# Multi-block sequence network ending in a 64-expert routed feed-forward stage

A Trainium2 kernel in Tile, and a series of changes to it. Each change is traced through the code, then its result is given.

`network` keeps the activations `X` in SBUF and runs the dense blocks inside the pools of `dense_pools`, then closes those pools and opens `moe_pools` for the expert stage. `router` normalises `X`, stores it as a high and low pair in `self.ht`, computes gate logits with `mm3` on the transposed copy `hT`, and writes `self.pos`, `self.wgt` and the overflow tables. `moe` takes the 64 experts in 32 pairs: `expert_block` gathers up to 64 tokens per expert with one-hot matmuls, streams six weight pieces per expert through the 14 `ew` slots on the sync queue, and scatters the weighted results into four PSUM accumulators. `moe_overflow` repeats the block in a runtime loop for experts with more than 64 tokens. The order between DMA queues and engines, and the reuse of slots, comes from dependencies that are tracked per tile.

## The inputs

The reference program's inputs, by name, type and shape:

~~~text
x: float32 [1, 256, 1024]
mem: float32 [1, 256, 1024]
norm_g: float32 [2, 6, 1024]
ssm_in_w: float32 [1, 1024, 5152]
ssm_conv_w: float32 [1, 4, 3072]
ssm_conv_b: float32 [1, 3072]
ssm_dt_bias: float32 [1, 32]
ssm_A_log: float32 [1, 32]
ssm_D: float32 [1, 32]
ssm_norm_g: float32 [1, 2048]
ssm_out_w: float32 [1, 2048, 1024]
cf_pw1_w: float32 [1, 1024, 2048]
cf_pw1_b: float32 [1, 2048]
cf_dw_w: float32 [1, 31, 1024]
cf_dw_b: float32 [1, 1024]
cf_ln_g: float32 [1, 1024]
cf_ln_b: float32 [1, 1024]
cf_pw2_w: float32 [1, 1024, 1024]
cf_pw2_b: float32 [1, 1024]
xa_mem_g: float32 [2, 1024]
xa_q_w: float32 [2, 1024, 1024]
xa_kv_w: float32 [2, 1024, 2048]
xa_o_w: float32 [2, 1024, 1024]
ffn_in_w: float32 [2, 1024, 5632]
ffn_conv_w: float32 [2, 3, 5632]
ffn_conv_b: float32 [2, 5632]
ffn_out_w: float32 [2, 2816, 1024]
p_2: float32 [2, 1, 256, 256]
positions_2: int32 [1, 256]
attn_norm_2: float32 [2, 1024]
ab_w_in_2: float32 [1, 1024, 3072]
ab_w_out_2: float32 [1, 1024, 1024]
diff_lam_q1_2: float32 [1, 4, 64]
diff_lam_k1_2: float32 [1, 4, 64]
diff_lam_q2_2: float32 [1, 4, 64]
diff_lam_k2_2: float32 [1, 4, 64]
diff_subln_2: float32 [1, 128]
moba_w_in_2: float32 [1, 1024, 3072]
moba_w_out_2: float32 [1, 1024, 1024]
mlp_norm_2: float32 [2, 1024]
w_ff1_2: float32 [2, 1024, 4096]
w_ff2_2: float32 [2, 4096, 1024]
ple_norm_2: float32 [2, 1024]
ple_gate_2: float32 [2, 1024, 1024]
ple_proj_2: float32 [2, 256, 1024]
final_norm_2: float32 [1024]
positions_3: int32 [1, 256]
attn_norm_w_3: float32 [1, 1024]
w_in_3: float32 [1, 1024, 6848]
hg_lower_bound_3: float32 [2, 1024]
hg_out_norm_w_3: float32 [1, 128]
mla_q_norm_w_3: float32 [1, 384]
mla_w_uq_3: float32 [1, 384, 1536]
mla_kv_norm_w_3: float32 [1, 256]
mla_w_ukv_3: float32 [1, 256, 2048]
w_branch_hgrn_3: float32 [1, 1024, 1024]
w_branch_mla_3: float32 [1, 1024, 1024]
w_out_3: float32 [1, 1024, 1024]
ffn_norm_w_3: float32 [1, 1024]
router_group_w_3: float32 [1, 1024, 8]
router_group_b_3: float32 [1, 8]
router_expert_w_3: float32 [1, 1024, 64]
router_expert_b_3: float32 [1, 64]
expert_w1_3: float32 [1, 64, 1024, 512]
expert_w3_3: float32 [1, 64, 1024, 512]
expert_w2_3: float32 [1, 64, 512, 1024]
final_norm_w_3: float32 [1024]
~~~

## The kernel

This version passes the check below. Parts that the changes do not touch are left out, as marked.

~~~python
import math
from contextlib import ExitStack
import numpy as np
import concourse.bass as bass
import concourse.tile as tile
from concourse import mybir
F32 = mybir.dt.float32
F32R = mybir.dt.float32r
BF16 = mybir.dt.bfloat16
I32 = mybir.dt.int32
U8 = mybir.dt.uint8
AF = mybir.ActivationFunctionType
OP = mybir.AluOpType
AX = mybir.AxisListType
PSUM = bass.MemoryType.PSUM
P = 128
T = 256
D = 1024
KD = 8
EPS = 1e-6
NEG = -30000.0
def phase(f):
    def g(self, *a, **kw):
        outer = self.sp
        with self.tc.tile_pool(name=self.nm(f.__name__), bufs=1, reuse_waits="tile") as sp:
            self.sp = sp
            r = f(self, *a, **kw)
        self.sp = outer
        return r
    return g
class Net:
    def __init__(self, tc, ctx, ins):
# ... lines 33 to 35 left out
        pool = lambda name, **kw: ctx.enter_context(tc.tile_pool(name=name, bufs=1, **kw))
# ... lines 37 to 41 left out
    def dense_pools(self, ctx):
        pool = lambda name: ctx.enter_context(self.tc.tile_pool(name=name, bufs=1))
        self.wp, self.bp, self.gp = pool("wp"), pool("bp"), pool("gp")
    def moe_pools(self, ctx):
        pool = lambda name: ctx.enter_context(self.tc.tile_pool(name=name, bufs=1, reuse_waits="tile"))
        self.ep, self.bp, self.gp = pool("ep"), pool("mb"), pool("mg")
        self.NBIG, self.NW4 = 2, 3
    def nm(self, s):
        self.uid += 1
        return f"{s}_{self.uid}"
    def const(self, shape, dt, name):
        return self.cp.tile(shape, dt, tag=name, name=name)
    def big(self, shape, dt=F32, name="b"):
        return self.bp.tile(shape, dt, tag="b", name=self.nm(name), bufs=self.NBIG)
    def small(self, shape, dt=F32, tag="s", bufs=2):
        return self.sp.tile(shape, dt, tag=tag, name=self.nm(tag), bufs=bufs)
    def w4(self, shape, dt=F32):
        return self.gp.tile(shape, dt, tag="w4", name=self.nm("w4"), bufs=self.NW4)
    def w2(self, shape, dt=F32):
        return self.gp.tile(shape, dt, tag="w2", name=self.nm("w2"), bufs=self.NW2)
    def w1(self, shape, dt=F32):
        return self.gp.tile(shape, dt, tag="w1", name=self.nm("w1"), bufs=self.NW1)
    def tiny(self, n, tag="t", bufs=8):
        return self.gp.tile([P, n], F32, tag=f"{tag}{n}", name=self.nm(tag), bufs=bufs)
    def junk(self, n):
        return self.gp.tile([P, 512], BF16, tag="junk", name=self.nm("junk"), bufs=2)[:, :n]
    def psum(self, name="ps", tag="ps"):
        return self.pp.tile([P, 512], F32, tag=tag, name=self.nm(name), bufs=4)
    NBIG = 9
    NRAW = 3
    NHL = 3
# ... lines 73 to 75 left out
    def setup(self):
        nc = self.nc
        ones = self.ones = self.const([P, P], F32, "ones")
        nc.gpsimd.memset(ones, 1.0)
        def sel(name, dt, base, cm, step, op, fill_in, fill_out):
            t = self.const([P, P], F32, name + "_f")
            nc.gpsimd.memset(t, fill_in)
# ... lines 83 to 133 left out
    def col(self, name, i, n=1):
        t, off = self.cols[name]
        return t[:, off + i:off + i + n]
    def bcast(self, ap, n=D, tag="bc", bufs=2):
        t = self.w4([P, n]) if n == D else self.small([P, n], F32, tag, bufs)
        self.nc.scalar.dma_start(t, ap.partition_broadcast(P))
        return t
    def chunk(self, parts):
        nc = self.nc
        raw = self.wp.tile([P, 2048], F32, tag="raw", name=self.nm("raw"), bufs=self.NRAW)
        hi = self.wp.tile([P, 2048], F32R, tag="hi", name=self.nm("hi"), bufs=self.NHL)
        lo = self.wp.tile([P, 2048], F32R, tag="lo", name=self.nm("lo"), bufs=self.NHL)
# ... lines 146 to 156 left out
    def mm3(self, out, a, b, start, stop):
        nc = self.nc
        nc.tensor.matmul(out, a[0], b[0], start=start, stop=False)
        nc.tensor.matmul(out, a[0], b[1], start=False, stop=False)
        nc.tensor.matmul(out, a[1], b[0], start=False, stop=stop)
# ... lines 162 to 171 left out
    def col_chunk(self, xT, w, c0, by_tile=False, tag="ga"):
        views, = self.chunk([self.w_cols(w, c0, 256)])
        return self.gemm_b_chunk(xT, views, 8, 256, by_tile, tag)
    def w_cols(self, w, c0, n):
        return w[:, c0:c0 + n].rearrange("(k p) n -> p k n", p=P)
    def w_rows(self, w, k0, kn):
        return w[k0 * P:(k0 + kn) * P, :].rearrange("(k p) n -> p k n", p=P)
    def gemm_a_acc(self, acc, views, xT, xk, kn, first, last, tts=(0, 1)):
        hi, lo = views
        nh = len(acc[0])
# ... lines 182 to 188 left out
    def gemm_a(self, w, xT, K, after=None):
        acc = [[self.psum("acc", "ga") for _ in range(2)] for _ in range(2)]
        self.gemm_a_rows(acc, w, [(k, xT, k) for k in range(0, K, 2)])
        return acc
# ... lines 193 to 205 left out
    def gemm_a_cols(self, w, xT, K, c0, n, tag="ga"):
        kn = min(K, 2048 // n)
        acc = [[self.psum("ac", tag)] for _ in range(2)]
        for k in range(0, K, kn):
            views, = self.chunk([w[k * P:(k + kn) * P, c0:c0 + n].rearrange("(k p) n -> p k n", p=P)])
            self.gemm_a_acc(acc, views, xT, k, kn, k == 0, k + kn >= K)
        return [a[0] for a in acc]
    def split(self, src, hi, lo, scale=None):
        nc = self.nc
        if scale is None:
            nc.scalar.copy(hi, src)
            nc.vector.tensor_sub(lo, src, hi.bitcast(F32))
        else:
            nc.scalar.activation(hi, src, AF.Copy, scale=scale)
            nc.vector.scalar_tensor_tensor(out=lo, in0=src, scalar=scale, in1=hi.bitcast(F32),
                                           op0=OP.mult, op1=OP.subtract)
    def pair(self, name, kn=KD):
        n = kn // 8
        assert kn == 8
        return (self.big([P, kn, T], F32R, name + "h"), self.big([P, kn, T], F32R, name + "l"))
# ... lines 226 to 235 left out
    def normed_tile(self, X, tt, g, out=None):
        nc = self.nc
        parts = []
        for h in range(2):
            c = slice(h * 512, (h + 1) * 512)
            ss = self.tiny(1)
            if h == 0:
                nc.scalar.activation(self.junk(512), X[:, tt, c], AF.Square, scale=1.0 / 32, accum_out=ss)
            else:
                nc.vector.scalar_tensor_tensor(out=self.junk(512), in0=X[:, tt, c], scalar=1.0 / D, in1=X[:, tt, c],
                                               op0=OP.mult, op1=OP.mult, accum_out=ss)
            parts.append(ss)
        r = self.rstd(parts)
        xn = self.w4([P, D]) if out is None else out
        for h in range(2):
            c = slice(h * 512, (h + 1) * 512)
            nc.vector.scalar_tensor_tensor(out=xn[:, c], in0=X[:, tt, c], scalar=r, in1=g[:, c],
                                           op0=OP.mult, op1=OP.mult)
        return xn
    def norm_T(self, X, g_ap, finish=None):
        g = self.bcast(g_ap)
        dst = self.pair("xT")
        for tt in range(2):
            if finish is not None:
                finish(tt)
            self.tile_T(self.normed_tile(X, tt, g), 8, dst, tt)
        return dst
    def tile_T(self, x, kn, dst, tt, k0=0):
        nc = self.nc
        for k in range(0, kn, 4):
            w = min(4, kn - k)
            ps = self.psum("tp").rearrange("p (j t) -> p j t", t=P)
            for j in range(w):
                nc.tensor.transpose(ps[:, j], x[:, (k + j) * P:(k + j + 1) * P], self.ident)
            o = tuple(t[:, k0 + k:k0 + k + w, tt * P:(tt + 1) * P] for t in dst)
            self.split(ps[:, :w], *o)
# ... lines 272 to 308 left out
    def fill(self, n=99):
        for _ in range(min(n, len(self.fillers))):
            self.fillers.pop(0)()
    def mem_kv(self, i):
        nc = self.nc
        w = self.I["xa_kv_w"][i]
        st = {}
        def start():
            M = self.big([P, 2, D], F32, "mem")
            nc.scalar.dma_start(M, self.I["mem"][0].rearrange("(t p) d -> p t d", p=P))
            st["m"] = self.norm_T(M, self.I["xa_mem_g"][i])
            self.kv[i] = (self.big([P, 8, T], F32, "kT"), self.big([P, 2, D], F32, "v"))
        def keys(c):
            if c == 0:
                start()
            nc.vector.tensor_copy(self.kv[i][0][:, 2 * c:2 * c + 2], self.col_chunk(st["m"], w, c * 256, tag="ps"))
        def values(c):
            ps = self.gemm_a_cols(w, st["m"], 8, D + c * 256, 256, "ps")
            for tt in range(2):
                nc.scalar.copy(self.kv[i][1][:, tt, c * 256:(c + 1) * 256], ps[tt][:, :256])
        self.fillers += [lambda c=c: keys(c) for c in range(4)] + [lambda c=c: values(c) for c in range(4)]
    @phase
    def ssm(self, X):
# ... lines 332 to 380 left out
        Y = [self.big([P, 2, D], F32, "Y") for _ in range(2)]
        BC = self.big([P, 8, T], F32, "BC")
# ... lines 383 to 410 left out
        CB = self.w4([P, 2, 4, P])
# ... lines 412 to 418 left out
        for g in range(4):
# ... lines 420 to 425 left out
            for c in range(2):
                py = self.psum("y")
                for q in range(2):
                    pseg = self.psum("seg").rearrange("p (h i) -> p h i", i=P)
                    E = self.w2([P, 4, P])
# ... lines 431 to 460 left out
        def yT(k):
            t = tuple(self.w2([P, 2, T], F32R) for _ in range(2))
            return self.transposed([Y[k // 8][:, tt, (k % 8) * P:(k % 8 + 2) * P] for tt in range(2)], 2,
                                   lambda j: self.col("ssm_norm_g", k + j), t)
# ... lines 465 to 549 left out
    def ffn(self, acc, up, w, n):
        ready = {0: up(0)}
        def x(c):
            if c + 1 < n:
                ready[c + 1] = up(c + 1)
            return ready.pop(c)
        self.gemm_a_rows(acc, w, [(2 * c, lambda c=c: x(c), 0) for c in range(n)])
    @phase
    def conformer(self, X, finish):
# ... lines 559 to 562 left out
        U = self.big([P, 8, T], F32, "U")
# ... lines 564 to 573 left out
        NPE = 8
# ... lines 575 to 607 left out
        done = self.post_norm(m, I["norm_g"][1, 1], X)
        def last(tt):
            for h in range(2):
                nc.vector.tensor_add(m[tt][h], acc[tt][h], b[:, h * 512:(h + 1) * 512])
            done(tt)
        return last
    def rope_tables(self, pos, inv, nf, tag):
        nc = self.nc
        pi_ = self.const([P, 2], I32, tag + "_pi")
        nc.gpsimd.dma_start(pi_, pos[0].rearrange("(t p) -> p t", p=P))
        pf = self.const([P, 2], F32, tag + "_pf")
        nc.vector.tensor_copy(pf, pi_)
        iv = self.const([P, nf], F32, tag + "_iv")
        nc.gpsimd.dma_start(iv, inv.partition_broadcast(P))
        ang = self.const([P, 2, nf], F32, tag + "_ang")
        for tt in range(2):
            nc.vector.tensor_scalar_mul(ang[:, tt], iv, pf[:, tt:tt + 1])
        c1 = 6.28125
        c2 = float(np.float32(np.round((2 * math.pi - c1) * 2 ** 21) / 2 ** 21))
        c3 = 2 * math.pi - c1 - c2
        magic = 1.5 * 2 ** 23
        out = []
        for nm, sh in (("cos", 0.25), ("sin", 0.0)):
            n = self.const([P, 2, nf], F32, tag + nm + "n")
            r = self.const([P, 2, nf], F32, tag + nm)
            nc.vector.tensor_scalar(out=n, in0=ang, scalar1=1 / (2 * math.pi), scalar2=sh, op0=OP.mult, op1=OP.add)
            nc.vector.tensor_scalar_add(n, n, magic)
            nc.vector.tensor_scalar_add(n, n, -magic)
            src = ang
            for c in (c1, c2, c3):
                nc.vector.scalar_tensor_tensor(out=r, in0=n, scalar=-c, in1=src, op0=OP.mult, op1=OP.add)
                src = r
            if sh:
                nc.vector.tensor_scalar_add(r, r, math.pi / 2)
            nc.vector.tensor_scalar(out=r, in0=r, scalar1=3.1415925, scalar2=-3.1415925, op0=OP.min, op1=OP.max)
            nc.scalar.activation(r, r, AF.Sin)
            out.append(r)
        return out
# ... lines 646 to 660 left out
    def masks2(self):
        nc = self.nc
        def sel(name, dt, base, cm, step, op, fill_in, fill_out):
            t = self.small([P, P], F32, "selt", 1)
            nc.gpsimd.memset(t, fill_in)
            nc.gpsimd.affine_select(out=t, in_=t, compare_op=op, fill=fill_out, base=base,
                                    pattern=[[step, P]], channel_multiplier=cm)
            u = self.const([P, P], dt, name)
            nc.gpsimd.tensor_copy(u, t)
            return u
# ... lines 671 to 673 left out
        self.nones = self.const([P, P], F32, "nones")
        nc.gpsimd.memset(self.nones, -1.0)
    masks2 = phase(masks2)
    def a_cols_to(self, w, xT, K, c0, n, dst):
        for c in range(0, n, 512):
            ps = self.gemm_a_cols(w, xT, K, c0 + c, 512)
            for tt in range(2):
                self.nc.scalar.copy(dst[:, tt, c:c + 512], ps[tt])
    def tok_to_ch(self, x, nb, dst):
        for b in range(0, nb, 2):
            ps = self.psum("tc").rearrange("p (j t) -> p j t", t=T)
            for j in range(2):
                for tt in range(2):
                    self.nc.tensor.transpose(ps[:, j, tt * P:(tt + 1) * P], x[:, tt, (b + j) * P:(b + j + 1) * P],
                                             self.ident)
            self.nc.vector.tensor_copy(dst[:, b:b + 2], ps)
    def causal_probs(self, sc, scale):
# ... lines 691 to 693 left out
        for tt, (a, b) in enumerate(regions):
            nc.vector.reduce_max(m[:, tt:tt + 1], sc[:, a:b], axis=AX.X, negate=True)
        nm = self.small([P, 2], F32, "cnm", 4)
        nc.vector.tensor_scalar_mul(nm, m, scale)
        p = self.w2([P, 384])
        s = self.small([P, 2], F32, "csm", 4)
        for tt, (a, b) in enumerate(regions):
            nc.scalar.activation(p[:, a:b], sc[:, a:b], AF.Exp, bias=nm[:, tt:tt + 1], scale=scale,
                                 accum_out=s[:, tt:tt + 1])
        r = self.small([P, 2], F32, "crc", 4)
# ... lines 704 to 714 left out
    def probs_T(self, p):
        nc = self.nc
        ps = self.psum("pT")
        for a in range(3):
            nc.tensor.transpose(ps[:, a * P:(a + 1) * P], p[:, a * P:(a + 1) * P], self.ident)
        pT = self.w2([P, 384])
        nc.vector.tensor_copy(pT, ps[:, :384])
        return pT
    def causal_out_T(self, out, v, pT):
        nc = self.nc
        nc.tensor.matmul(out, v[:, 0], pT[:, 0:256], start=True, stop=False, skip_group_check=True)
        nc.tensor.matmul(out[:, 128:256], v[:, 1], pT[:, 256:384], start=False, stop=True, skip_group_check=True)
    @phase
    def even_mixer(self, X, finish):
# ... lines 729 to 751 left out
        V = self.big([P, 2, D], F32, "abv")
# ... lines 753 to 757 left out
        self.a_cols_to(w, xT, 8, 1024, 512, av)
        mT = self.pair("mT")
        for hp in range(4):
            o = self.psum("so")
# ... lines 762 to 812 left out
        for tt in range(2):
# ... lines 814 to 817 left out
            r = self.rstd([ss], 4)
            hv = lambda t: t.rearrange("p (h d) -> p h d", d=P)
            nc.vector.tensor_tensor(out=hv(ob[:, tt]), in0=hv(po[tt]), in1=r[:, :, None].to_broadcast([P, 4, P]),
                                    op=OP.mult)
        self.transposed([ob[:, 0], ob[:, 1]], 4, lambda k: gsub, mT, 4)
        acc = self.gemm_a(I["ab_w_out_2"][0], mT, 8)
        return self.add_acc(X, acc)
    def add_acc(self, X, acc):
        def finish(tt):
            for h in range(2):
                c = slice(h * 512, (h + 1) * 512)
                self.nc.vector.tensor_add(X[:, tt, c], acc[tt][h], X[:, tt, c])
        return finish
    @phase
    def odd_mixer(self, X, finish):
# ... lines 833 to 837 left out
        V = self.big([P, 2, D], F32, "mv")
        oT = self.pair("moT")
        def project(c):
            for dst, c0 in ((qT, 0), (kT, D)):
                t = self.w4([P, 2, 512])
                self.a_cols_to(w, xT, 8, c0 + c * 512, 512, t)
                for tt in range(2):
                    self.rope(t[:, tt].rearrange("p (h d) -> p h d", d=64), 8, 8, cos[:, tt], sin[:, tt])
                self.tok_to_ch(t, 4, dst[:, 4 * c:4 * c + 4])
            self.a_cols_to(w, xT, 8, 2 * D + c * 512, 512, V[:, :, c * 512:(c + 1) * 512])
# ... lines 848 to 868 left out
    def relu2_mlp(self, X, i, finish):
# ... lines 870 to 872 left out
        def up(c):
            ps = self.col_chunk(xT, I["w_ff1_2"][i], c * 256, c == 0, "ps")
            r = self.w2([P, 2, T])
            nc.scalar.activation(r, ps, AF.Relu)
            hid = tuple(self.w2([P, 2, T], F32R) for _ in range(2))
            s = self.w2([P, 2, T])
            nc.vector.tensor_mul(s, r, r)
# ... lines 880 to 884 left out
    def ple(self, X, i, finish):
# ... lines 886 to 888 left out
        nc.scalar.dma_start(pt, I["p_2"][i, 0].rearrange("(t p) d -> p t d", p=P))
        pT = tuple(self.w2([P, 2, T], F32R) for _ in range(2))
        self.transposed([pt[:, 0], pt[:, 1]], 2, None, pT)
        acc = [[self.psum("acc", "ga") for _ in range(2)] for _ in range(2)]
# ... lines 893 to 897 left out
        acc = self.gemm_a(I["ple_gate_2"][i], xT, 8)
        def last(tt):
            for h in range(2):
                c = slice(h * 512, (h + 1) * 512)
                g = self.w2([P, 512])
                nc.scalar.activation(g, acc[tt][h], AF.Sigmoid)
                nc.vector.tensor_mul(g, g, pp[:, tt, c])
                nc.vector.tensor_add(X[:, tt, c], X[:, tt, c], g)
        return last
    def final_norm(self, X, g_ap, finish=None):
        nc = self.nc
        g = self.bcast(g_ap)
        def last(tt):
            if finish is not None:
                finish(tt)
            self.normed_tile(X, tt, g, X[:, tt])
        return last
    def hgrn(self, xT, w, beside):
        nc, I = self.nc, self.I
        NH = 8
# ... lines 918 to 929 left out
        V = self.big([P, 2, D], F32, "hv")
# ... lines 931 to 948 left out
        Pm = [[self.w2([P, 4, P]) for _ in range(2)] for _ in range(2)]
        def products(kq_l, kq_r, m, hg, first=False):
            for tt in range(2):
                ps = self.psum("hp").rearrange("p (h t) -> p h t", t=P)
# ... lines 953 to 955 left out
                mask = self.hgmask[:, m:m + 1].to_broadcast([P, 4, P])
                if first:
                    nc.vector.memset(Pm[hg][tt], 0.0)
                nc.vector.copy_predicated(Pm[hg][tt], mask, ps)
        halves = lambda t, m: t.rearrange("p h (n a r) -> p (h n) a r", a=2, r=m)
        for hg in range(2):
            s = slice(hg * 4, hg * 4 + 4)
# ... lines 963 to 972 left out
            for lv, m in enumerate((32, 16, 8, 4, 2)):
                kq = self.w4([P, 4, T])
                o2, b2 = halves(kq, m), halves(b[:, s], m)
                n = o2.shape[1]
                ref = b2[:, :, 0, m - 1:m].to_broadcast([P, n, m])
                nc.gpsimd.tensor_sub(o2[:, :, 0], ref, b2[:, :, 0])
                nc.vector.tensor_sub(o2[:, :, 1], b2[:, :, 1], ref)
                nc.scalar.activation(kq, kq, AF.Exp)
                nc.gpsimd.tensor_mul(o2[:, :, 0], o2[:, :, 0], halves(k[:, s], m)[:, :, 0])
                nc.vector.tensor_mul(o2[:, :, 1], o2[:, :, 1], halves(q[:, s], m)[:, :, 1])
                products(kq, kq, lv, hg)
        G = beside()
# ... lines 985 to 988 left out
        for hg in range(2):
            s = slice(hg * 4, hg * 4 + 4)
            kd = self.w4([P, 4, T])
            v = lambda t: t.rearrange("p h (c r) -> p (h c) r", r=64)
            bb = v(b[:, s])
            nc.vector.tensor_sub(v(kd), bb[:, :, 63:64].to_broadcast([P, 16, 64]), bb)
# ... lines 995 to 1003 left out
        S = [self.w4([P, D]) for _ in range(3)]
        for c in range(3):
            r0, tt = (c % 2) * 64, c // 2
            for hg in range(2):
# ... lines 1008 to 1012 left out
                if c == 0:
                    nc.scalar.copy(S[0][:, hg * 512:(hg + 1) * 512], ps)
                else:
                    for h in range(4):
                        cc = slice((hg * 4 + h) * P, (hg * 4 + h + 1) * P)
# ... lines 1018 to 1020 left out
        O = kdT
        hv = lambda t: t.rearrange("p (h d) -> p h d", d=P)
        for tt in range(2):
            for hg in range(2):
# ... lines 1025 to 1042 left out
            nc.vector.tensor_mul(O[:, tt], O[:, tt], G[:, tt])
        return self.transposed([O[:, 0], O[:, 1]], 8, lambda k: self.col("hg_out_norm_w_3", 0), self.pair("oaT"))
    hgrn = phase(hgrn)
    @phase
    def mla(self, xT, w):
# ... lines 1048 to 1064 left out
        cT = {}
        for nm, c0, n, g in (("q", 0, 384, "mla_q_norm_w_3"), ("kv", 384, 256, "mla_kv_norm_w_3")):
            for tt in range(2):
                ss = self.tiny(1)
# ... lines 1069 to 1071 left out
                nc.vector.tensor_scalar_mul(v, v, r)
            cT[nm] = tuple((self.w4 if n > 256 else self.w2)([P, n // P, T], F32R) for _ in range(2))
            self.transposed([cc[0][:, c0:c0 + n], cc[1][:, c0:c0 + n]], n // P, lambda k, g=g: self.col(g, k), cT[nm])
        qn, kn, V = (self.big([P, 8, T], F32, n) for n in ("qn", "kn", "mlv"))
        V = V.rearrange("p a t -> p (a t)").rearrange("p (t d) -> p t d", t=2)
        qp = self.w4([P, 2, 512])
        for hp in range(4):
# ... lines 1079 to 1086 left out
            for tt in range(2):
                o = pp[:, tt * P:(tt + 1) * P].rearrange("p (j d) -> p j d", j=2)
                for k in range(3):
                    ww = tuple(t[:, k].rearrange("p (j d) -> p j d", j=2)[:, :, 128:192] for t in (hi, lo))
                    self.mm3(o, tuple(t[:, k, tt * P:(tt + 1) * P] for t in cT["q"]), ww, k == 0, k == 2)
                nc.scalar.copy(qp[:, tt, hp * P:(hp + 1) * P], pp[:, tt * P:(tt + 1) * P])
        for tt in range(2):
# ... lines 1094 to 1096 left out
        for g in range(2):
# ... lines 1098 to 1106 left out
            for tt in range(2):
                pv = self.psum("ukv")
                for k in range(2):
                    ww = tuple(t[:, k].rearrange("p (j d) -> p j d", j=4)[:, :, 128:256] for t in (hi, lo))
                    self.mm3(pv.rearrange("p (j d) -> p j d", j=4),
                             tuple(t[:, k, tt * P:(tt + 1) * P] for t in cT["kv"]), ww, k == 0, k == 1)
                nc.scalar.copy(V[:, tt, g * 512:(g + 1) * 512], pv)
        oT = self.pair("obT")
        for hp in range(4):
            o = self.psum("o").rearrange("p (j t) -> p j t", j=2)
# ... lines 1117 to 1126 left out
    def masks3(self):
        nc = self.nc
        self.hgmask = self.const([P, 7, P], U8, "hgmask")
        t = self.w4([P, 7, P])
        nc.gpsimd.dma_start(t, self.I["hgmask"].rearrange("l s t -> s l t"))
        nc.gpsimd.tensor_copy(self.hgmask, t)
        self.cmask = self.const([P, T], F32, "cmask")
        nc.gpsimd.memset(self.cmask, 1.0)
        nc.gpsimd.memset(self.cmask.rearrange("p (c r) -> p c r", r=64)[:, :, 0:1], 0.0)
    @phase
    def mix3(self, X, finish):
# ... lines 1138 to 1142 left out
        def beside():
# ... lines 1144 to 1150 left out
            G = self.big([P, 2, D], F32, "G")
# ... lines 1152 to 1156 left out
        oa = self.hgrn(xT, w, beside)
        y = self.pair("y3")
        for c in range(4):
            t = self.w2([P, 2, T])
# ... lines 1161 to 1165 left out
        return self.add_acc(X, acc)
    def first_max(self, e, n, iota, tag):
        nc = self.nc
        sm = lambda k: self.small([P, k], F32, f"fm{tag}{k}", 2)
        m = sm(1)
        nc.vector.reduce_max(m, e, axis=AX.X)
        c = self.small([P, n], F32, f"fc{tag}", 2)
        nc.vector.tensor_scalar(out=c, in0=e, scalar1=m, scalar2=-1000.0, op0=OP.is_ge, op1=OP.mult)
        nc.vector.scalar_tensor_tensor(out=c, in0=c, scalar=1000.0, in1=iota[:, :n], op0=OP.add, op1=OP.add)
        i = self.small([P, 1], F32, f"fi{tag}", 2)
        nc.vector.tensor_reduce(out=i, in_=c, axis=AX.X, op=OP.min)
        oh = self.small([P, n], F32, f"fo{tag}", 2)
        nc.vector.tensor_scalar(out=oh, in0=iota[:, :n], scalar1=i, scalar2=None, op0=OP.is_equal)
        return oh, i, m
    @phase
    def router(self, X):
        nc, I = self.nc, self.I
        iota = self.iota
        g = self.bcast(I["ffn_norm_w_3"][0])
        xn = [self.normed_tile(X, tt, g) for tt in range(2)]
        for tt in range(2):
            self.split(xn[tt], self.ht[0][:, tt], self.ht[1][:, tt])
        hT = tuple(self.ep.tile([P, 2048], F32R, tag="ew", name=self.nm("hT"), bufs=self.NEW)
                   .rearrange("p (k t) -> p k t", k=8) for _ in range(2))
        for tt in range(2):
            self.tile_T(xn[tt], 8, hT, tt)
        rw = self.small([P, 8, 72], F32, "rw", 1)
        nc.scalar.dma_start(rw[:, :, 0:8], self.w_cols(I["router_group_w_3"][0], 0, 8))
        nc.scalar.dma_start(rw[:, :, 8:72], self.w_cols(I["router_expert_w_3"][0], 0, 64))
        rh, rl = (self.small([P, 8, 72], F32R, f"rw{e}", 1) for e in "hl")
        self.split(rw, rh, rl)
        rb = self.small([P, 72], F32, "rb", 1)
        nc.scalar.dma_start(rb[:, 0:8], I["router_group_b_3"][0].partition_broadcast(P))
        nc.scalar.dma_start(rb[:, 8:72], I["router_expert_b_3"][0].partition_broadcast(P))
        A = self.small([P, 2, 64], F32, "A", 1)
        for tt in range(2):
            ps = self.psum("lg")[:, :72]
            for k in range(8):
                self.mm3(ps, tuple(t[:, k, tt * P:(tt + 1) * P] for t in hT), (rh[:, k], rl[:, k]), k == 0, k == 7)
            L = self.small([P, 72], F32, "L", 2)
            nc.vector.tensor_add(L, ps, rb)
            s1 = lambda n: self.small([P, 1], F32, n, 2)
            ohg, gi, gm = self.first_max(L[:, 0:8], 8, iota, "g")
            ngm = s1("ngm")
            nc.vector.tensor_scalar_mul(ngm, gm, -1.0)
# ... lines 1211 to 1218 left out
            nc.vector.reduce_sum(es, pr.rearrange("p g e -> p e g"), axis=AX.X)
            oh1, i1, m1 = self.first_max(es, 8, iota, "a")
            es2 = self.small([P, 8], F32, "es2", 2)
            nc.vector.scalar_tensor_tensor(out=es2, in0=oh1, scalar=-1e30, in1=es, op0=OP.mult, op1=OP.add)
            oh2, i2, m2 = self.first_max(es2, 8, iota, "b")
            nm1 = s1("nm1")
            nc.vector.tensor_scalar_mul(nm1, m1, -1.0)
# ... lines 1226 to 1243 left out
            for j, i in enumerate((i1, i2)):
                e = s1(f"ei{j}")
                nc.vector.scalar_tensor_tensor(out=e, in0=gi, scalar=8.0, in1=i, op0=OP.mult, op1=OP.add)
                w = s1(f"ew{j}")
                nc.vector.tensor_mul(w, pw[j], den)
                o = self.small([P, 64], F32, f"oe{j}", 2)
                nc.vector.tensor_scalar(out=o, in0=iota[:, :64], scalar1=e, scalar2=None, op0=OP.is_equal)
                oe.append((o, w))
            nc.vector.tensor_add(A[:, tt], oe[0][0], oe[1][0])
            nc.vector.tensor_scalar_mul(self.wgt[:, tt], oe[0][0], oe[0][1])
            nc.vector.scalar_tensor_tensor(out=self.wgt[:, tt], in0=oe[1][0], scalar=oe[1][1], in1=self.wgt[:, tt],
                                           op0=OP.mult, op1=OP.add)
        tri_lt = self.small([P, P], F32, "tri_lt", 1)
        nc.vector.tensor_sub(tri_lt, self.tri_le, self.ident)
        ps = self.psum("pos")
        nc.tensor.matmul(ps[:, 0:64], tri_lt, A[:, 0], start=True, stop=True)
        nc.tensor.matmul(ps[:, 64:128], self.ones, A[:, 0], start=True, stop=False)
# ... lines 1261 to 1263 left out
        pv = ps[:, 0:128].rearrange("p (t e) -> p t e", t=2)
        nc.vector.scalar_tensor_tensor(out=self.pos, in0=pv, scalar=1.0, in1=A, op0=OP.add, op1=OP.mult)
        nc.vector.tensor_scalar_add(self.pos, self.pos, -1.0)
        cnt, nb = self.small([P, 64], F32, "cnt", 1), self.small([P, 64], F32, "nb", 1)
        nc.vector.tensor_copy(cnt, ps[:, 128:192])
        nc.vector.tensor_scalar(out=nb, in0=cnt, scalar1=64.5, scalar2=None, op0=OP.is_ge)
        for th in (128.5, 192.5):
            nc.vector.scalar_tensor_tensor(out=nb, in0=cnt, scalar=th, in1=nb, op0=OP.is_ge, op1=OP.add)
        inc = self.small([P, 64], F32, "inc", 1)
        nc.vector.tensor_tensor_scan(out=inc, data0=self.ones[:, :64], data1=nb, initial=0.0, op0=OP.mult, op1=OP.add)
        done = self.small([P, 8, 64], F32, "done", 1)
        nc.vector.tensor_tensor(out=done, in0=inc[:, None, :].to_broadcast([P, 8, 64]),
                                in1=iota[:, :8, None].to_broadcast([P, 8, 64]), op=OP.is_le)
        nc.vector.reduce_sum(self.ovf[:, 0:8], done, axis=AX.X)
        nc.vector.tensor_tensor(out=done, in0=done, in1=nb[:, None, :].to_broadcast([P, 8, 64]), op=OP.mult)
        off = self.ovf[:, 8:16]
        nc.vector.reduce_sum(off, done, axis=AX.X)
        nc.vector.tensor_sub(off, iota[:, :8], off)
        nc.vector.tensor_scalar(out=off, in0=off, scalar1=1.0, scalar2=64.0, op0=OP.add, op1=OP.mult)
        oi = self.small([P, 16], F32, "oi", 1)
        nc.vector.tensor_scalar_min(oi[:, 0:8], self.ovf[:, 0:8], 63.0)
        nc.vector.tensor_copy(oi[:, 8:9], inc[:, 63:64])
        nc.vector.tensor_copy(self.ovi[:, 0:9], oi[:, 0:9])
    def expert_weights(self, pool, e):
        nc, I = self.nc, self.I
        src = []
        for n in ("expert_w1_3", "expert_w3_3"):
            w = I[n][0, e]
            src += [w[c * 512:(c + 1) * 512, :].rearrange("(k p) n -> p k n", p=P) for c in range(2)]
        w = I["expert_w2_3"][0, e]
        src += [w[c * 256:(c + 1) * 256, :].rearrange("(k p) n -> p k n", p=P) for c in range(2)]
        return src
    def ew_tile(self, ap):
        t = self.ep.tile([P, 2048], F32, tag="ew", name=self.nm("ew"), bufs=self.NEW)
        v = t.rearrange("p (k n) -> p k n", k=ap.shape[1])
        self.nc.sync.dma_start(v, ap)
        return v
    NEW = 14
    def expert_block(self, acc, ws, posx, wgtx, base, first, last):
        nc = self.nc
        n = len(ws)
        N = n * 64
        oh = self.small([P, 2, n, 64], F32R, f"oh{n}", 2)
        ow = self.small([P, 2, n, 64], F32, f"ow{n}", 2)
        for tt in range(2):
            nc.vector.tensor_tensor(out=oh[:, tt], in0=posx(tt), in1=base, op=OP.is_equal)
            nc.vector.tensor_tensor(out=ow[:, tt], in0=oh[:, tt].bitcast(F32), in1=wgtx(tt), op=OP.mult)
        fl = lambda t: t.rearrange("p n s -> p (n s)")
        xg = self.small([P, 8, N], F32, f"xg{n}", 2)
        for kk in range(2):
            ps = self.psum("xg").rearrange("p (k s) -> p k s", k=4)
            for k in range(4):
                o = ps[:, k, :N]
                c = slice((kk * 4 + k) * P, (kk * 4 + k + 1) * P)
                for tt in range(2):
                    for e in range(2):
                        nc.tensor.matmul(o, self.ht[e][:, tt, c], fl(oh[:, tt]), start=tt == 0 and e == 0,
                                         stop=tt == 1 and e == 1)
            nc.scalar.copy(xg[:, kk * 4:kk * 4 + 4], ps[:, :, :N])
        pt = self.psum("ow").rearrange("p (t s) -> p t s", t=4)
        for tt in range(2):
            nc.tensor.transpose(pt[:N, tt, :P], fl(ow[:, tt]), self.ident)
        owT = self.small([P, 2, P], F32, f"owT{n}", 2)
        nc.vector.tensor_copy(owT[:N], pt[:N, 0:2])
        H = [self.psum("h1"), self.psum("h3")]
        for m in range(2):
            for c in range(2):
                w = [self.ew_tile(s[2 * m + c]) for s in ws]
                for k in range(4):
                    for e in range(n):
                        nc.tensor.matmul(H[m][e * 64:(e + 1) * 64], xg[:, c * 4 + k, e * 64:(e + 1) * 64], w[e][:, k],
                                         start=c == 0 and k == 0, stop=c == 1 and k == 3, skip_group_check=True)
        hid = self.small([P, 512], F32, "hid", 2)
        nc.scalar.activation(hid[:N], H[0][:N], AF.Silu)
        nc.vector.tensor_mul(hid[:N], H[1][:N], hid[:N])
        pt = self.psum("hT").rearrange("p (f s) -> p f s", f=4)
        for f in range(4):
            nc.tensor.transpose(pt[:, f, :N], hid[:N, f * P:(f + 1) * P], self.ident[:N, :N])
        hT = self.small([P, 4, N], F32, f"hT{n}", 2)
        nc.vector.tensor_copy(hT, pt[:, :, :N])
        Y = [self.psum("y0"), self.psum("y1")]
        for c in range(2):
            w = [self.ew_tile(s[4 + c]) for s in ws]
            for k in range(2):
                for h in range(2):
                    for e in range(n):
                        nc.tensor.matmul(Y[h][e * 64:(e + 1) * 64], hT[:, c * 2 + k, e * 64:(e + 1) * 64],
                                         w[e][:, k, h * 512:(h + 1) * 512],
                                         start=c == 0 and k == 0, stop=c == 1 and k == 1, skip_group_check=True)
        y = self.small([P, D], F32, "y", 2)
        for h in range(2):
            c = slice(h * 512, (h + 1) * 512)
            (nc.scalar.copy if h == 0 else nc.vector.tensor_copy)(y[:N, c], Y[h][:N])
        for tt in range(2):
            for h in range(2):
                nc.tensor.matmul(acc[tt][h], owT[:N, tt], y[:N, h * 512:(h + 1) * 512], start=first, stop=last)
    def moe_setup(self):
        nc = self.nc
        ii = self.const([P, 64], I32, "iotai")
        nc.gpsimd.iota(ii, pattern=[[1, 64]], base=0, channel_multiplier=0)
        self.iota = self.const([P, 64], F32, "iota")
        nc.vector.tensor_copy(self.iota, ii)
        self.pos = self.const([P, 2, 64], F32, "pos")
        self.wgt = self.const([P, 2, 64], F32, "wgt")
        self.ovf = self.const([P, 16], F32, "ovf")
        self.ovi = self.const([P, 16], I32, "ovi")
    @phase
    def moe(self, X):
        nc = self.nc
        acc = [[self.psum("moe", "ga") for _ in range(2)] for _ in range(2)]
        base = self.iota[:, None, :].to_broadcast([P, 2, 64])
        for p in range(32):
            e0 = 2 * p
            view = lambda t: (lambda tt: t[:, tt, e0:e0 + 2, None].to_broadcast([P, 2, 64]))
            self.expert_block(acc, [self.expert_weights(None, e0 + i) for i in range(2)], view(self.pos),
                              view(self.wgt), base, p == 0, p == 31)
        return self.add_acc(X, acc)
    @phase
    def moe_overflow(self, X):
        nc, tc = self.nc, self.tc
        n = nc.values_load(self.ovi[0:1, 8:9], min_val=0, max_val=8)
        with tc.For_i(0, n, 1) as i:
            e = nc.values_load(self.ovi[0:1, bass.ds(i, 1)], engines=[mybir.EngineType.SP], min_val=0, max_val=63)
            col = self.small([P, 2], F32, "ocol", 1)
            nc.vector.tensor_copy(col[:, 0:1], self.ovf[:, bass.ds(i, 1)])
            nc.vector.tensor_copy(col[:, 1:2], self.ovf[:, bass.ds(i + 8, 1)])
            ohe = self.small([P, 64], F32, "ohe", 1)
            nc.vector.tensor_scalar(out=ohe, in0=self.iota, scalar1=col[:, 0:1], scalar2=None, op0=OP.is_equal)
            pe, we = self.small([P, 2], F32, "pe", 1), self.small([P, 2], F32, "we", 1)
            for tt in range(2):
                junk = self.small([P, 64], F32, "ojunk", 1)
                for src, dst in ((self.pos, pe), (self.wgt, we)):
                    nc.vector.scalar_tensor_tensor(out=junk, in0=src[:, tt], scalar=1.0, in1=ohe, op0=OP.mult,
                                                   op1=OP.mult, accum_out=dst[:, tt:tt + 1])
            base = self.small([P, 64], F32, "obase", 1)
            nc.vector.tensor_scalar(out=base, in0=self.iota, scalar1=col[:, 1:2], scalar2=None, op0=OP.add)
            acc = [[self.psum("moe", "ga") for _ in range(2)] for _ in range(2)]
            view = lambda t: (lambda tt: t[:, tt:tt + 1, None].to_broadcast([P, 1, 64]))
            self.expert_block(acc, [self.expert_weights(None, e)], view(pe), view(we), base[:, None, :], True, True)
            finish = self.add_acc(X, acc)
            finish(0)
            finish(1)
    def network(self, out):
        nc, tc = self.nc, self.tc
        X = self.const([P, 2, D], F32, "X")
        nc.sync.dma_start(X, self.I["x"][0].rearrange("(t p) d -> p t d", p=P))
        with ExitStack() as ctx:
            self.dense_pools(ctx)
            self.setup()
            self.load_cols(COLS)
            self.masks2()
            self.rope2 = self.rope_tables(self.I["positions_2"], self.I["inv8"], 8, "r2")
            self.rope3 = self.rope_tables(self.I["positions_3"], self.I["inv32"], 32, "r3")
            self.masks3()
            self.moe_setup()
            self.kv = [None, None]
            self.mem_kv(0)
            f = self.ssm(X)
            f = self.xattn(X, 0, f)
            self.mem_kv(1)
            f = self.conv_ffn(X, 0, f)
            f = self.conformer(X, f)
            f = self.xattn(X, 1, f)
            f = self.conv_ffn(X, 1, f)
            for i in range(2):
                f = (self.odd_mixer if i else self.even_mixer)(X, f)
                f = self.relu2_mlp(X, i, f)
                f = self.ple(X, i, f)
            f = self.final_norm(X, self.I["final_norm_2"], f)
            f = self.mix3(X, f)
            f(0)
            f(1)
        with ExitStack() as ctx:
            self.moe_pools(ctx)
            self.ht = self.pair("ht")
            self.ht = tuple(t.rearrange("p a t -> p (a t)").rearrange("p (t d) -> p t d", t=2) for t in self.ht)
            self.router(X)
            f = self.moe(X)
            f(0)
            f(1)
            self.moe_overflow(X)
            f = self.final_norm(X, self.I["final_norm_w_3"])
            for tt in range(2):
                f(tt)
                nc.sync.dma_start(out[0, tt * P:(tt + 1) * P, :], X[:, tt])
COLS = ["ssm_conv_w", "ssm_conv_b", "ssm_norm_g", "cf_pw1_b", "cf_dw_w", "cf_dw_b", "cf_ln_g", "cf_ln_b",
        "ffn_conv_w", "ffn_conv_b", "diff_subln_2", "hg_lower_bound_3", "hg_out_norm_w_3", "mla_q_norm_w_3", "mla_kv_norm_w_3"]
def shape_constants():
    s, t = np.arange(P)[:, None], np.arange(P)[None, :]
    mask = np.zeros((7, P, P), np.float32)
    for i, m in enumerate((32, 16, 8, 4, 2, 1)):
        mask[i] = (s // (2 * m) == t // (2 * m)) & (s % (2 * m) < m) & (t % (2 * m) >= m)
    mask[6] = s == t
# ... lines 1457 to 1462 left out
def build(inputs):
# ... lines 1464 to 1466 left out
    for name, a in {**inputs, **shape_constants()}.items():
        a = np.ascontiguousarray(a)
        arrays[f"in_{name}_dram"] = a
        aps[name] = nc.dram_tensor(f"in_{name}_dram", a.shape, mybir.dt.from_np(a.dtype), kind="ExternalInput").ap()
    out = nc.dram_tensor("out_0_dram", (1, T, D), F32, kind="ExternalOutput").ap()
    with tile.TileContext(nc) as tc, ExitStack() as ctx:
        Net(tc, ctx, aps).network(out)
    return nc, arrays
def kernel(**inputs):
    from concourse.bass_utils import run_bass_kernel_spmd
    nc, arrays = build(inputs)
    r = run_bass_kernel_spmd(nc, [arrays], core_ids=[0])
    return r.results[0]["out_0_dram"]
~~~

## The check

Each version is built for the chip and then run in the instruction-level simulator with its race detector on. The run must end, and the outputs must be finite and agree with the reference within bounds. A version can fail by a data race (a PSUM bank conflict among them), a semaphore race, a deadlock, NaN or inf, wrong values, a read of memory that it has not written, or a refusal by the build. The simulator fills memory that was never written with NaN and refuses most reads of bytes that still belong to an earlier tile. Tile gives a tile its slot at its first write; tiles of one tag take their slots in the order in which the code first writes them, while other ready work may be reordered; a deadlock over slots is found when the kernel is built.

## Change 1, to the kernel above

~~~diff
--- before.py
+++ after.py
@@ -1185,8 +1185,7 @@
         xn = [self.normed_tile(X, tt, g) for tt in range(2)]
         for tt in range(2):
             self.split(xn[tt], self.ht[0][:, tt], self.ht[1][:, tt])
-        hT = tuple(self.ep.tile([P, 2048], F32R, tag="ew", name=self.nm("hT"), bufs=self.NEW)
-                   .rearrange("p (k t) -> p k t", k=8) for _ in range(2))
+        hT = tuple(self.small([P, KD, T], F32R, f"hT{e}", 1) for e in "hl")
         for tt in range(2):
             self.tile_T(xn[tt], 8, hT, tt)
         rw = self.small([P, 8, 72], F32, "rw", 1)
@@ -1284,6 +1283,7 @@
         nc.vector.tensor_scalar_min(oi[:, 0:8], self.ovf[:, 0:8], 63.0)
         nc.vector.tensor_copy(oi[:, 8:9], inc[:, 63:64])
         nc.vector.tensor_copy(self.ovi[:, 0:9], oi[:, 0:9])
+        nc.vector.tensor_copy(self.cnti, cnt)
     def expert_weights(self, pool, e):
         nc, I = self.nc, self.I
         src = []
@@ -1293,15 +1293,19 @@
         w = I["expert_w2_3"][0, e]
         src += [w[c * 256:(c + 1) * 256, :].rearrange("(k p) n -> p k n", p=P) for c in range(2)]
         return src
-    def ew_tile(self, ap):
-        t = self.ep.tile([P, 2048], F32, tag="ew", name=self.nm("ew"), bufs=self.NEW)
-        v = t.rearrange("p (k n) -> p k n", k=ap.shape[1])
-        self.nc.sync.dma_start(v, ap)
+    def ew_tile(self, ap, cond=None):
+        v = self.ring[self.turn % self.NEW].rearrange("p (k n) -> p k n", k=ap.shape[1])
+        self.turn += 1
+        if cond is None:
+            self.nc.sync.dma_start(v, ap)
+        else:
+            self.nc.sync.dma_start(v, ap, cond=cond, bounds_check="skip_entire_dma")
         return v
     NEW = 14
-    def expert_block(self, acc, ws, posx, wgtx, base, first, last):
+    def expert_block(self, acc, ws, posx, wgtx, base, first, last, conds=None):
         nc = self.nc
         n = len(ws)
+        conds = conds or [None] * n
         N = n * 64
         oh = self.small([P, 2, n, 64], F32R, f"oh{n}", 2)
         ow = self.small([P, 2, n, 64], F32, f"ow{n}", 2)
@@ -1328,7 +1332,7 @@
         H = [self.psum("h1"), self.psum("h3")]
         for m in range(2):
             for c in range(2):
-                w = [self.ew_tile(s[2 * m + c]) for s in ws]
+                w = [self.ew_tile(s[2 * m + c], q) for s, q in zip(ws, conds)]
                 for k in range(4):
                     for e in range(n):
                         nc.tensor.matmul(H[m][e * 64:(e + 1) * 64], xg[:, c * 4 + k, e * 64:(e + 1) * 64], w[e][:, k],
@@ -1343,7 +1347,7 @@
         nc.vector.tensor_copy(hT, pt[:, :, :N])
         Y = [self.psum("y0"), self.psum("y1")]
         for c in range(2):
-            w = [self.ew_tile(s[4 + c]) for s in ws]
+            w = [self.ew_tile(s[4 + c], q) for s, q in zip(ws, conds)]
             for k in range(2):
                 for h in range(2):
                     for e in range(n):
@@ -1359,14 +1363,18 @@
                 nc.tensor.matmul(acc[tt][h], owT[:N, tt], y[:N, h * 512:(h + 1) * 512], start=first, stop=last)
     def moe_setup(self):
         nc = self.nc
-        ii = self.const([P, 64], I32, "iotai")
+        tile_ = lambda shape, dt, name: self.gp.tile(shape, dt, tag=name, name=name, bufs=1)
+        ii = tile_([P, 64], I32, "iotai")
         nc.gpsimd.iota(ii, pattern=[[1, 64]], base=0, channel_multiplier=0)
-        self.iota = self.const([P, 64], F32, "iota")
-        nc.vector.tensor_copy(self.iota, ii)
-        self.pos = self.const([P, 2, 64], F32, "pos")
-        self.wgt = self.const([P, 2, 64], F32, "wgt")
-        self.ovf = self.const([P, 16], F32, "ovf")
-        self.ovi = self.const([P, 16], I32, "ovi")
+        self.iota = tile_([P, 64], F32, "iota")
+        nc.gpsimd.tensor_copy(self.iota, ii)
+        self.pos = tile_([P, 2, 64], F32, "pos")
+        self.wgt = tile_([P, 2, 64], F32, "wgt")
+        self.ovf = tile_([P, 16], F32, "ovf")
+        self.ovi = tile_([P, 16], I32, "ovi")
+        self.cnti = tile_([P, 64], I32, "cnti")
+        self.ring = [self.ep.tile([P, 2048], F32, tag=f"ew{i}", name=f"ew{i}", bufs=1) for i in range(self.NEW)]
+        self.turn = 0
     @phase
     def moe(self, X):
         nc = self.nc
@@ -1375,8 +1383,12 @@
         for p in range(32):
             e0 = 2 * p
             view = lambda t: (lambda tt: t[:, tt, e0:e0 + 2, None].to_broadcast([P, 2, 64]))
+            conds = None
+            if p >= 2:
+                conds = [nc.values_load(self.cnti[0:1, e0 + i:e0 + i + 1], engines=[mybir.EngineType.SP],
+                                        min_val=0, max_val=T) > 0 for i in range(2)]
             self.expert_block(acc, [self.expert_weights(None, e0 + i) for i in range(2)], view(self.pos),
-                              view(self.wgt), base, p == 0, p == 31)
+                              view(self.wgt), base, p == 0, p == 31, conds)
         return self.add_acc(X, acc)
     @phase
     def moe_overflow(self, X):
@@ -1415,7 +1427,6 @@
             self.rope2 = self.rope_tables(self.I["positions_2"], self.I["inv8"], 8, "r2")
             self.rope3 = self.rope_tables(self.I["positions_3"], self.I["inv32"], 32, "r3")
             self.masks3()
-            self.moe_setup()
             self.kv = [None, None]
             self.mem_kv(0)
             f = self.ssm(X)
@@ -1435,6 +1446,7 @@
             f(1)
         with ExitStack() as ctx:
             self.moe_pools(ctx)
+            self.moe_setup()
             self.ht = self.pair("ht")
             self.ht = tuple(t.rearrange("p a t -> p (a t)").rearrange("p (t d) -> p t d", t=2) for t in self.ht)
             self.router(X)
~~~

The change keeps the expert weights in fourteen persistent `ring` tiles, skips the loads of experts with a zero count from the third pair on, moves `hT` to `small`, and runs `moe_setup` in the expert stage's pools. Two things are to be checked: whether every `ring` tile holds finite written data before a load into it can be skipped, and whether a skipped expert contributes exactly zero to `acc`.

`expert_block` with two experts issues eight loads in its `m` and `c` loops and four in its `Y` loop, 12 per pair. `ew_tile` sends load number `self.turn` to `self.ring[self.turn % self.NEW]`, with `NEW = 14`. `conds` stays `None` for p = 0 and p = 1, so loads 0 to 23 are unconditional, and loads 0 to 13 already write every ring tile. The first load under a condition is number 24. Each ring tile is created once under its own tag, so a skipped load leaves that same tile with finite weights of its own earlier load.

`self.pos` is `(pv + 1) * A - 1`, which is -1 wherever `A` is 0. `base` holds 0 to 63, so for an expert without tokens `OP.is_equal` yields 0 everywhere, and `oh` and `ow` are zero. Its columns of `xg` are then zero, and zero times finite weights makes its rows of `H` zero. The product with `H[1]` zeroes `hid`, hence `hT` and `Y`. Its rows of `owT` are zero too. The matmuls still run with their flags unchanged, so `acc` receives exactly zero.

Verdict: it passes the check.

Result: the version passed the check.

## Change 2, to the kernel above

~~~diff
--- before.py
+++ after.py
@@ -1185,8 +1185,7 @@
         xn = [self.normed_tile(X, tt, g) for tt in range(2)]
         for tt in range(2):
             self.split(xn[tt], self.ht[0][:, tt], self.ht[1][:, tt])
-        hT = tuple(self.ep.tile([P, 2048], F32R, tag="ew", name=self.nm("hT"), bufs=self.NEW)
-                   .rearrange("p (k t) -> p k t", k=8) for _ in range(2))
+        hT = tuple(self.small([P, KD, T], F32R, f"hT{e}", 1) for e in "hl")
         for tt in range(2):
             self.tile_T(xn[tt], 8, hT, tt)
         rw = self.small([P, 8, 72], F32, "rw", 1)
~~~

The change allocates the router's two `hT` tiles from the phase's own pool, under tags of their own, instead of from the `ew` slots of `ep`. Two things are to be checked: whether the router's pool has room for both `hT` tiles beside `ep`, `bp` and `gp`, and whether `expert_block` reuses the bytes of `hT` only after the router's matmuls have read them.

Each `hT` tile is [P, 8, 256] of F32R, 8 KiB per partition, so the two add 16 KiB to the router's pool. Its other printed tiles, mainly three of `rw` size at 2.25 KiB and `done` at 2 KiB, come to roughly 14 KiB. Beside that pool stand 14 `ew` slots and two `b` slots of 8 KiB, three `w4` slots of 4 KiB and 2 KiB of `junk`, 142 KiB. The sum is near 172 KiB before `cp`, which holds `X` at 8 KiB and the constants, and the Trainium skill, page "SBUF — State Buffer", gives about 208 KiB usable. The phase pool of `moe`, with `oh2`, `ow2`, `xg2`, `owT2`, `hid`, `hT2` and `y` twice each, also takes 30 KiB at this place, so the router's pool needs little more than the kernel already gives there.

`tile_T` writes `hT`, and `mm3` reads `t[:, k, tt * P:(tt + 1) * P]` for eight `k` and two `tt`. The pool closes after those lines. `phase` opens the next one with `reuse_waits="tile"`, and a tile's release depends on all its accessors. The first write over those bytes in `expert_block` therefore follows the router's matmuls.

Verdict: it passes the check.

Result: the version passed the check.

## Change 3, on top of change 1

~~~diff
--- before.py
+++ after.py
@@ -1383,12 +1383,8 @@
         for p in range(32):
             e0 = 2 * p
             view = lambda t: (lambda tt: t[:, tt, e0:e0 + 2, None].to_broadcast([P, 2, 64]))
-            conds = None
-            if p >= 2:
-                conds = [nc.values_load(self.cnti[0:1, e0 + i:e0 + i + 1], engines=[mybir.EngineType.SP],
-                                        min_val=0, max_val=T) > 0 for i in range(2)]
             self.expert_block(acc, [self.expert_weights(None, e0 + i) for i in range(2)], view(self.pos),
-                              view(self.wgt), base, p == 0, p == 31, conds)
+                              view(self.wgt), base, p == 0, p == 31)
         return self.add_acc(X, acc)
     @phase
     def moe_overflow(self, X):
~~~

The change removes the count-based conditions from `moe`, so every expert's weights are loaded unconditionally into the `ring` tiles. Two things are to be checked: whether each load into a `ring` tile waits for the matmuls that read its previous contents, and whether `expert_block` and `ew_tile` take the plain `dma_start` path for every load when `conds` is left out.

Load number `self.turn` goes to `self.ring[self.turn % self.NEW]`, and each pair issues 12 loads. Load 14, the third of pair 1, returns to ring tile 0, whose contents were read by pair 0's `H` matmuls for its first expert. Those matmuls stand earlier in the code and access the same tile object, so the tracked write-after-read dependency makes the `dma_start` wait for them. They need `xg`, PSUM slots that earlier tiles release, and no load beyond their own `w` list, so the wait ends. The 32 pairs make 384 loads, and 384 modulo 14 is 6, so `moe_overflow` uses ring tiles 6 to 11 on every trip.

`moe` now calls `expert_block` with seven arguments after `self`, so `conds` takes its default `None`. `conds = conds or [None] * n` makes it two entries long, `zip(ws, conds)` yields both experts, and `ew_tile` receives `cond=None`. That selects `self.nc.sync.dma_start(v, ap)` for every load. `self.cnti` is still written and has no reader in `moe`, which changes no value.

Verdict: it passes the check.

Result: the version passed the check.

## Change 4, on top of change 1

~~~diff
--- before.py
+++ after.py
@@ -1332,7 +1332,7 @@
         H = [self.psum("h1"), self.psum("h3")]
         for m in range(2):
             for c in range(2):
-                w = [self.ew_tile(s[2 * m + c], q) for s, q in zip(ws, conds)]
+                w = [self.ew_tile(s[2 * m + c]) for s in ws]
                 for k in range(4):
                     for e in range(n):
                         nc.tensor.matmul(H[m][e * 64:(e + 1) * 64], xg[:, c * 4 + k, e * 64:(e + 1) * 64], w[e][:, k],
~~~

The change makes the loads of the first two weight matrices unconditional and leaves only the third matrix's loads under `conds`. Two things are to be checked: whether every `ring` tile that a skipped third-matrix load leaves in place already holds finite written data, and whether `hT` is zero for an expert with no tokens, so that stale weights add nothing to `Y`.

`ew_tile` advances `self.turn` on both of its paths, so the numbering stays at 12 loads per pair: 0 to 7 within a pair for the first two matrices, 8 to 11 for the third. Pairs 0 and 1 have `conds` of `None`, so loads 0 to 23 all run and fill the 14 ring tiles. The first load that can be skipped is number 24 + 8 = 32. Every tile it can fall on was written by an unconditional load, and a skipped load leaves finite expert weights of an earlier turn in that same tile.

For an expert without tokens `A` is 0 in its column, `self.pos` is -1 there, and `base` runs from 0 to 63. `oh` is therefore zero, and its 64 columns of `xg` are zero. Its rows of `H[0]` and `H[1]` are sums of zero times weights that were really loaded, so they are zero. `nc.vector.tensor_mul(hid[:N], H[1][:N], hid[:N])` keeps `hid` zero, and the transpose gives zero columns of `hT`. The stale third matrix is multiplied by those zeros, so its rows of `Y` stay zero.

Verdict: it passes the check.

Result: the version passed the check.

## Change 5, on top of change 2

~~~diff
--- before.py
+++ after.py
@@ -1185,7 +1185,7 @@
         xn = [self.normed_tile(X, tt, g) for tt in range(2)]
         for tt in range(2):
             self.split(xn[tt], self.ht[0][:, tt], self.ht[1][:, tt])
-        hT = tuple(self.small([P, KD, T], F32R, f"hT{e}", 1) for e in "hl")
+        hT = self.pair("hT")
         for tt in range(2):
             self.tile_T(xn[tt], 8, hT, tt)
         rw = self.small([P, 8, 72], F32, "rw", 1)
~~~

The change takes the router's `hT` from `self.pair`, that is from the `b` tag of `bp`, instead of from the phase's own pool. Two things are to be checked: whether the `NBIG` slots that `moe_pools` sets can serve `hT` while `expert_block` still has `self.ht` to read, and whether the pair's shape and dtype fit `tile_T` and `mm3`.

`moe_pools` sets `self.NBIG, self.NW4 = 2, 3`, and `big` hands out tag `b` with `bufs=self.NBIG`, so `mb` has two such slots. `self.ht = self.pair("ht")` needs two, and its first writes, the `self.split(xn[tt], self.ht[0][:, tt], self.ht[1][:, tt])` lines, stand before `tile_T`. Both slots are taken when `tile_T` first writes the high half of `hT`, so that tile waits for `ht` to be released.

`ht` is read by `nc.tensor.matmul(o, self.ht[e][:, tt, c], fl(oh[:, tt])` in every `expert_block`. Those matmuls need `oh`, `oh` needs `self.pos`, `self.pos` needs `A`, and `A` comes from the logits that `mm3` computes from `hT`. The circle is closed. The weight loads need no routing, so they fill the 14 `ew` slots with pair 0's 12 pieces and two of pair 1. The fifteenth waits for `H` matmuls that need `xg` from the same gather.

`pair` returns two [P, 8, T] tiles of F32R, which `tile_T` and `mm3` index as before, so shape and dtype hold. The slots decide: the build finds no order.

Verdict: it deadlocks.

Result: the version deadlocked.

~~~text
DeadlockException: Deadlock detected!
Tile hTh_2827_18854 (needed by I-18861, InstTensorCopy from kernel.py::216) is waiting for a slot of tag 'b' of pool 'mb' (bufs=2); all of that tag's slots are held by hth_2809_18817, htl_2810_18818.
Tile ew_2962_19337 (needed by I-19338, InstDMACopy from kernel.py::1298) is waiting for a slot of tag 'ew' of pool 'ep' (bufs=14); all of that tag's slots are held by ew_2933_19184, ew_2934_19186, ew_2935_19196, ew_2936_19198, ew_2937_19208, ew_2938_19210, ew_2939_19220, ew_2940_19222, ew_2946_19244, ew_2947_19246, ew_2948_19256, ew_2949_19258, ew_2960_19325, ew_2961_19327.
If the tiles on a line above must be live at the same time, raise bufs= for their tag or give some of them another tag.
  line 1476, in kernel: nc, arrays = build(inputs)
[cut]
~~~

## Change 6, on top of change 1

~~~diff
--- before.py
+++ after.py
@@ -1185,7 +1185,8 @@
         xn = [self.normed_tile(X, tt, g) for tt in range(2)]
         for tt in range(2):
             self.split(xn[tt], self.ht[0][:, tt], self.ht[1][:, tt])
-        hT = tuple(self.small([P, KD, T], F32R, f"hT{e}", 1) for e in "hl")
+        hT = tuple(self.ep.tile([P, 2048], F32R, tag="ew", name=self.nm("hT"), bufs=self.NEW)
+                   .rearrange("p (k t) -> p k t", k=8) for _ in range(2))
         for tt in range(2):
             self.tile_T(xn[tt], 8, hT, tt)
         rw = self.small([P, 8, 72], F32, "rw", 1)
@@ -1294,8 +1295,8 @@
         src += [w[c * 256:(c + 1) * 256, :].rearrange("(k p) n -> p k n", p=P) for c in range(2)]
         return src
     def ew_tile(self, ap, cond=None):
-        v = self.ring[self.turn % self.NEW].rearrange("p (k n) -> p k n", k=ap.shape[1])
-        self.turn += 1
+        t = self.ep.tile([P, 2048], F32, tag="ew", name=self.nm("ew"), bufs=self.NEW)
+        v = t.rearrange("p (k n) -> p k n", k=ap.shape[1])
         if cond is None:
             self.nc.sync.dma_start(v, ap)
         else:
@@ -1373,8 +1374,6 @@
         self.ovf = tile_([P, 16], F32, "ovf")
         self.ovi = tile_([P, 16], I32, "ovi")
         self.cnti = tile_([P, 64], I32, "cnti")
-        self.ring = [self.ep.tile([P, 2048], F32, tag=f"ew{i}", name=f"ew{i}", bufs=1) for i in range(self.NEW)]
-        self.turn = 0
     @phase
     def moe(self, X):
         nc = self.nc
~~~

The change replaces the persistent `ring` tiles by a fresh `ew` tile for every load, keeps the conditional loads, and returns `hT` to the `ew` tag. Two things are to be checked: whether every `ew` tile that a matmul reads holds bytes it may read when its load is skipped, and whether the `NEW` slots are released in time for `hT` and the later loads.

`ew_tile` now creates a new tile of tag `ew` per call, and from p = 2 on its only write is the `dma_start` with `cond` and `bounds_check="skip_entire_dma"`. Before that pair, two `hT` tiles and 24 loads have passed through 14 slots, so the new tile comes to a slot that an earlier tile used. For an expert with count 0 the transfer writes no byte, yet `nc.tensor.matmul(H[m][e * 64:(e + 1) * 64], ...)` still reads `w[e][:, k]`. Those bytes belong to the earlier weight tile of that slot. In the version it starts from, the ring tile was one object and its earlier load was its own write. Here the read is refused. The values alone would do no harm, since finite old weights would meet that expert's zero columns of `xg`; what the read breaks is the rule on bytes that belong to an earlier tile.

`hT` is first written before any load, so it and pair 0's 12 loads make 14. `mm3` releases `hT` without needing an expert weight, and each `ew` tile is released by its own matmuls, which wait for no load later than their own `w` list. The slots circulate; the skipped tile's read fails.

Verdict: it reads memory that it has not written, or goes out of bounds.

Result: the version read memory that it had not written, or went out of bounds.

~~~text
RuntimeError: Attempt to read data for sbuf tensor ew_2987_19488 (id: 2396) accessed memory that's potentially conflicting with
  - ew_2948_19258 (line 1298, 
~~~

## Change 7, on top of change 1

~~~diff
--- before.py
+++ after.py
@@ -1347,7 +1347,7 @@
         nc.vector.tensor_copy(hT, pt[:, :, :N])
         Y = [self.psum("y0"), self.psum("y1")]
         for c in range(2):
-            w = [self.ew_tile(s[4 + c], q) for s, q in zip(ws, conds)]
+            w = [self.ew_tile(s[4 + c]) for s in ws]
             for k in range(2):
                 for h in range(2):
                     for e in range(n):
~~~

The change makes the loads of the third weight matrix unconditional and leaves the first two matrices' loads under `conds`. Two things are to be checked: whether every `ring` tile read by the `H` matmuls after a skipped load holds finite written data, and whether `xg` is zero for an expert with no tokens, so that stale weights leave its part of `H` zero.

Only the loads in the `m` and `c` loops carry `q` now, eight of the 12 per pair, and `ew_tile` still advances `self.turn` for each call. `conds` is `None` for p = 0 and p = 1, so loads 0 to 23 run and write all 14 tiles of `self.ring`. The first load that can be skipped is number 24, which falls on ring tile 10, written by load 10 of pair 0. Every later skipped load likewise falls on a tile that holds some expert's finite weights, and it is the same tile object, so the `H` matmuls read bytes that tile has written.

An expert with no tokens has a zero column in `A`, so its column of `self.pos` is -1 for every token. `base` is `self.iota`, 0 to 63, and `OP.is_equal` gives a zero `oh`. The gather matmuls multiply finite `self.ht` by that zero, so its 64 columns of `xg` are zero. These columns are the stationary operand for its own rows `H[m][e * 64:(e + 1) * 64]`, so stale weights are multiplied by zero. Its part of `H` is zero, and the freshly loaded third matrix then meets a zero `hT`.

Verdict: it passes the check.

Result: the version passed the check.

## Change 8, to the kernel above

~~~diff
--- before.py
+++ after.py
@@ -1435,6 +1435,7 @@
             f(1)
         with ExitStack() as ctx:
             self.moe_pools(ctx)
+            self.moe_setup()
             self.ht = self.pair("ht")
             self.ht = tuple(t.rearrange("p a t -> p (a t)").rearrange("p (t d) -> p t d", t=2) for t in self.ht)
             self.router(X)
~~~

The change calls `moe_setup` a second time, after `moe_pools`, while the earlier call in the dense stage remains. Two things are to be checked: whether the second set of `const` tiles can take the single slots of the same tags in `cp` from the first set, and whether every reader of `iota`, `pos`, `wgt`, `ovf` and `ovi` uses the tiles that are written.

`const` gives each tile a tag equal to its name in `cp`, and a slot is taken at the first write. The first `moe_setup` writes two tiles: `nc.gpsimd.iota` fills `ii` and `nc.vector.tensor_copy` fills `self.iota` from it. Its `pos`, `wgt`, `ovf` and `ovi` are created without a write, so they hold no slot. The last access of the first `ii` is that copy. The first `iota` has that copy as its only printed access, since the printed readers run after the second call. Both are released once the copy has run, and the copy needs nothing from the second set, so the second `nc.gpsimd.iota` gets its slot. Tags and shapes are equal, so `cp` does not grow.

The second call rebinds all five attributes before `self.router(X)`. `router` takes `iota = self.iota` after that and writes `self.pos`, `self.wgt`, `self.ovf` and `self.ovi` of the second set. `moe` and `moe_overflow` look up the same attributes when they are traced. Every reader therefore meets a tile of the second set that has been written, and `iota` again holds 0 to 63.

Verdict: it passes the check.

Result: the version passed the check.
